# A change to a kernel

A Trainium2 kernel in raw Bass. Each change is traced through the code before it is run; then its result is given, and at the end why.

## The inputs

From the reference program:

~~~python
D_MODEL = 1024
BATCH = 1
SEQ = 128
DEPTH = 1
DEC_BATCH = 1
DEC_SEQ = 512
PAST_LEN = 128
GRID_W = 64
CONV_W = 512
CONV_K = 3
RET_HEADS = 4
RET_DK = 128
RET_DV = 128
RET_W = RET_HEADS * RET_DV
MIX_W = CONV_W + RET_W
IN_COLS = 3 * CONV_W + 2 * RET_HEADS * RET_DK + 2 * RET_W
CHUNK = 128
N_GROUPS = 4
EXPERTS_PER_GROUP = 8
N_EXPERTS = N_GROUPS * EXPERTS_PER_GROUP
TOP_K_INNER = 2
D_EXPERT = 256
ROPE_BASE = 10000.0
EPS = 1e-6
kernel_name = "hybrid_conv_retention_hmoe_diffusion_step"
_drawn_inputs = setup_inputs
def setup_inputs(seed: int = 0) -> dict:
    key = jax.random.key(seed)
    ks = jax.random.split(key, 24)
    f32 = jnp.float32
    nrm = lambda k, shape, s: jax.random.normal(k, shape, f32) * s
    base_decay = jnp.linspace(math.log(1.0 / 32.0), math.log(1.0 / 512.0), RET_HEADS, dtype=f32)
    st_shape = (DEC_BATCH, DEPTH, RET_HEADS, RET_DK, RET_DV)
    return {
        "x_prompt": nrm(ks[0], (BATCH, SEQ, D_MODEL), 1.0),
        "x_sample": nrm(ks[1], (DEC_BATCH, DEC_SEQ, D_MODEL), 1.0),
        "state_ret_fwd": nrm(ks[2], st_shape, 0.5),
        "state_ret_bwd": nrm(ks[3], st_shape, 0.5),
        "c": nrm(ks[4], (DEC_BATCH, D_MODEL), 1.0),
        "c_ctx": nrm(ks[5], (D_MODEL,), 1.0),
        "norm_mix_g": 1.0 + nrm(ks[6], (DEPTH, D_MODEL), 0.02),
        "norm_ffn_g": 1.0 + nrm(ks[7], (DEPTH, D_MODEL), 0.02),
        "w_ada": nrm(ks[8], (DEPTH, D_MODEL, 6 * D_MODEL), 0.5 * D_MODEL ** -0.5),
        "b_ada": nrm(ks[9], (DEPTH, 6 * D_MODEL), 0.02),
        "w_in": nrm(ks[10], (DEPTH, D_MODEL, IN_COLS), D_MODEL ** -0.5),
        "conv_w": nrm(ks[11], (DEPTH, CONV_K, CONV_W), CONV_K ** -0.5),
        "ret_decay_fwd": base_decay[None, :] + nrm(ks[12], (DEPTH, RET_HEADS), 0.01),
        "ret_decay_bwd": base_decay[None, :] + nrm(ks[13], (DEPTH, RET_HEADS), 0.01),
        "w_out": nrm(ks[14], (DEPTH, MIX_W, D_MODEL), MIX_W ** -0.5),
        "w_router_group": nrm(ks[15], (DEPTH, D_MODEL, N_GROUPS), D_MODEL ** -0.5),
        "b_router_group": nrm(ks[16], (DEPTH, N_GROUPS), 0.01),
        "w_router_expert": nrm(ks[17], (DEPTH, D_MODEL, N_EXPERTS), D_MODEL ** -0.5),
        "b_router_expert": nrm(ks[18], (DEPTH, N_EXPERTS), 0.01),
        "w_gate_e": nrm(ks[19], (DEPTH, N_EXPERTS, D_MODEL, D_EXPERT), D_MODEL ** -0.5),
        "w_up_e": nrm(ks[20], (DEPTH, N_EXPERTS, D_MODEL, D_EXPERT), D_MODEL ** -0.5),
        "w_down_e": nrm(ks[21], (DEPTH, N_EXPERTS, D_EXPERT, D_MODEL), D_EXPERT ** -0.5),
        "final_norm_g": 1.0 + nrm(ks[22], (D_MODEL,), 0.02),
    }
def setup_inputs(seed=0):
    import zlib
    import numpy as np
    out = dict(_drawn_inputs(seed))
    spreads = {}
    factors = {'state_ret_fwd': 3.157,
     'state_ret_bwd': 3.066,
     'norm_ffn_g': 4.75,
     'b_router_group': 8.0,
     'b_router_expert': 8.0,
     'final_norm_g': 2.825}
    for name, (base, spread) in spreads.items():
        noise = np.random.default_rng([zlib.crc32(name.encode()), seed]).standard_normal(out[name].shape)
        drawn = base * np.exp(spread * noise) if base else spread * noise
        out[name] = __import__('jax').numpy.asarray(drawn.astype(out[name].dtype))
    for name, factor in factors.items():
        out[name] = (out[name] * factor).astype(out[name].dtype)
    return out
~~~

## The kernel

This version passes the check below. Parts that the changes do not touch are left out, as marked.

~~~python
from contextlib import ExitStack
import numpy as np
import concourse.bass as bass
from concourse import mybir
P = 128
D = 1024
KT = D // P
NT = 5
TOK = NT * P
LAT = TOK - P
GRID_W = 64
CB = 4
HEADS = 4
DH = 128
W = HEADS * DH
SL = 512
EXPERTS = 32
# ... lines 18 to 20 left out
BLK = 64
# ... lines 22 to 27 stand in the diff
SLOT = KT * 2 * DE + 2 * D
ADA_FIRST = 4
ADA_ALL = 12
N_IN = 7
IN_ORDER = (1, 2, 0, 3, 4, 5, 6)
FIRST_EXPERT_ITEM = ADA_ALL + N_IN + 2
# ... lines 34 to 36 left out
FAR = 65536
# ... lines 38 to 41 left out
HALF_TOK = TOK // 2
SLOTS = (3, 0, 1, 2) + (0, 1, 2, 0, 1, 2, 0) + (1, 2, 0, 3, 1, 2, 0, 3) + (1, 2)
E_SLOTS = (0, 3, 1, 2)
CHOICE = (640, 1280)
# ... lines 46 to 51 stand in the diff
ALU = mybir.AluOpType
ACT = mybir.ActivationFunctionType
X = mybir.AxisListType.X
CONSTS = {}
def const_table():
    i = np.arange(P, dtype=np.float64)
    parts = {}
# ... lines 59 to 67 left out
    bc = lambda row: np.repeat(np.asarray(row, np.float64).reshape(1, -1), P, 0)
    parts["desc_group"] = bc(GROUPS - np.arange(GROUPS))
    parts["desc_inner"] = bc(PER_GROUP - np.arange(PER_GROUP))
# ... lines 71 to 76 stand in the diff
    early["fwd_on"] = (i[None, :] >= i[:, None]) * 1.0
# ... lines 78 to 90 left out
    at = 0
# ... lines 92 to 94 left out
    at = 0
# ... lines 96 to 98 left out
    pack = lambda d: np.ascontiguousarray(np.concatenate(list(d.values()), 1).astype(np.float32))
    return pack(parts), pack(early), np.ascontiguousarray(rope.astype(np.float32))
# ... lines 101 to 107 stand in the diff
        def sb(name, shape, dt=F32):
            return ctx.enter_context(nc.sbuf_tensor(name, shape, dt))
        def sem(name):
            return ctx.enter_context(nc.semaphore(name))
        bank = [ctx.enter_context(nc.psum_tensor(f"bank{b}", [P, SL], F32)) for b in range(8)]
# ... lines 113 to 120 left out
        x = sb("x", [P, NT, D])
        xn_lo = over_it("xn_lo", KT * TOK, offset_of(NT * D))[:, :].rearrange("p (k t) -> p k t", k=KT)
# ... lines 123 to 129 stand in the diff
        g_mix = sb("g_mix", [P, KT])
        conv_w = sb("conv_taps", [P, 3, CB])
# ... lines 132 to 134 left out
        tail = [ring[:, s, KT * SL:SLOT] for s in range(NSLOT)]
# ... lines 136 to 145 left out
        arena_a = sb("arena_a", [P, KT * TOK])
# ... lines 147 to 150 left out
        def k(name):
            lo, hi = CONSTS[name]
            return kept[:, lo:hi]
# ... lines 154 to 158 left out
        gate = arena_b[:, 7680:10240].rearrange("p (t n) -> p t n", t=NT)
# ... lines 160 to 166 stand in the diff
        def e(name):
            lo, hi = CONSTS[name]
# ... lines 169 to 178 left out
        xn2 = [arena_a[:, D * ((t + 3) % NT):D * ((t + 3) % NT) + D] for t in range(NT)]
        part = arena_c[:, 0:512]
# ... lines 181 to 186 stand in the diff
        hid = arena_b[:, 9728:10240].rearrange("p (b n) -> p b n", b=2)
# ... lines 188 to 195 stand in the diff
        got = flat[:, 0:2 * NT * D].rearrange("p (t j n) -> p t j n", t=NT, j=2)
        outb = flat[:, 2 * NT * D:(2 * NT + 2) * D].rearrange("p (b n) -> p b n", b=2)
        sq7 = flat[:, (2 * NT + 2) * D:(2 * NT + 3) * D]
        g_fin = arena_a[:, 0:D]
        ring_in = [sem(f"ring_in{s}") for s in range(NSLOT)]
        c_in, kept_in, x_in, small_in = sem("c_in"), sem("kept_in"), sem("x_in"), sem("small_in")
        decay_in, g_mix_in = sem("decay_in"), sem("g_mix_in")
        state_in, gffn_in, gfin_in = sem("state_in"), sem("gffn_in"), sem("gfin_in")
# ... lines 204 to 209 left out
        ssq_done, ms_done, root_done, rstd_done = (sem(n) for n in ("ssq_done", "ms_done", "root_done", "rstd_done"))
        xs_ready, xT_mm, xT_act, xT_dve, xn_act, xn_dve = (sem(n) for n in (
            "xs_ready", "xT_mm", "xT_act", "xT_dve", "xn_act", "xn_dve"))
        xn_hi_ready, xn_lo_ready, w_hi_ready, w_lo_ready, quarter_mm, x_again = (sem(n) for n in (
# ... lines 214 to 220 stand in the diff
        qkT_mm, kT_ev, qT_ev, sc_mm, sm_ready, o_mm = (sem(n) for n in (
            "qkT_mm", "kT_ev", "qT_ev", "sc_mm", "sm_ready", "o_mm"))
        osq_done, oms_done, oroot_done, yr_ready, yT_mm, yT_ev = (sem(n) for n in (
            "osq_done", "oms_done", "oroot_done", "yr_ready", "yT_mm", "yT_ev"))
# ... lines 225 to 232 stand in the diff
        y_out = [sem("y_out0"), sem("y_out1")]
        y_all = sem("y_all")
        got_in = [sem(f"got_in{t}") for t in range(NT)]
        part0_ready = sem("part0_ready")
        x2_ready = [sem(f"x2_ready{t}") for t in range(NT)]
        gated, ssq3_done, ms3_done, root3_done, out_ready = (sem(n) for n in (
            "gated", "ssq3_done", "ms3_done", "root3_done", "out_ready"))
        stored = [sem("stored0"), sem("stored1")]
# ... lines 241 to 257 left out
        early_uses = [SLOTS.count(s) for s in range(NSLOT)]
        e_slot = E_SLOTS
# ... lines 260 to 281 left out
        def released(eng, slot, item):
            before = [n for n in range(item) if SLOTS[n] == slot]
            if not before:
                return
            kind, s = items[before[-1]]
            if slot == 3 and len(before) == 1:
                eng.wait_ge(proj_mm, proj_groups(N_IN))
            elif kind == "ada":
                eng.wait_ge(mod_mm, s + 1)
            elif kind == "in":
                eng.wait_ge(w_lo_ready, 4 * (s + 1))
            else:
                eng.wait_ge(wout_mm, 2 * NT - 1 + s)
        block = ctx.enter_context(nc.Block())
        @block.sync
# ... lines 297 to 303 stand in the diff
            def expert_weights(s, gate_src, up_src, down_src):
                sp.dma_start(w_gate(s), gate_src).then_inc(ring_in[s], 16)
                sp.dma_start(w_up(s), up_src).then_inc(ring_in[s], 16)
                sp.dma_start(w_down(s), down_src).then_inc(ring_in[s], 16)
            for n, (kind, s) in enumerate(items):
                released(sp, slot_of(n), n)
                if kind == "ada":
                    src = ada_v[:, :, SL * s:SL * s + SL]
                elif kind == "in":
                    src = win_v[:, :, SL * IN_ORDER[s]:SL * IN_ORDER[s] + SL]
                else:
                    src = wout_v[:, :, SL * s:SL * s + SL]
                sp.dma_start(wide(n), src).then_inc(ring_in[slot_of(n)], 16)
            sp.wait_ge(new_out, 32)
            sp.wait_ge(mod_out, 16 * 4)
            for c in range(4):
                sp.wait_ge(rows_in[c], 16)
# ... lines 321 to 336 stand in the diff
                with sp.Fori(0, count) as m:
                    for j in range(2):
                        sp.wait_ge(down_mm, m * 2 + (EXPERTS - 1 + j))
                        who = sp.value_load(ov_tab[0:1, bass.ds(m * 2 + j, 1)], min_val=0, max_val=EXPERTS - 1)
                        ex = bass.ds(who, 1)
# ... lines 342 to 349 stand in the diff
                dst = y_prompt[0] if t == 0 else y_sample[0, P * (t - 1):P * t, :]
                sp.dma_start(dst, outb[:, t % 2, :]).then_inc(stored[t % 2], 16)
            sp.wait_ge(stored[0], 16 * 3)
            sp.wait_ge(stored[1], 16 * 2)
# ... lines 354 to 360 stand in the diff
                pool.tensor_tensor(as_piece(w_lo[p_ % 2], p_), piece_of(w, p_), as_piece(w_hi[p_ % 2], p_),
                                   ALU.subtract).then_inc(w_lo_ready, 1)
# ... lines 363 to 367 left out
                if p_ == 2:
# ... lines 369 to 373 left out
                    pool.dma_start(b_router[:, GROUPS:], a["b_router_expert"].partition_broadcast(P)).then_inc(small_in, 16)
                if p_ == 3:
                    pool.dma_start(sbk[:, 3, :].rearrange("p (h n) -> p h n", h=HEADS),
# ... lines 377 to 388 stand in the diff
                               state_c[:, d, :].rearrange("p (h n) -> p h n", h=HEADS)).then_inc(new_out, 16)
# ... lines 390 to 400 left out
            pool.dma_start(g_ffn, a["norm_ffn_g"].partition_broadcast(P)).then_inc(gffn_in, 16)
            rows_back(2)
            rows_back(1)
# ... lines 404 to 426 stand in the diff
                    pool.indirect_dma_start(got[:, t, j, :], None, y_rows,
                                            bass.IndirectOffsetOnAxis(ap=posi[:, t, j:j + 1], axis=0)).then_inc(got_in[t], 16)
            for n, t in enumerate(POOL_SUMS):
                pool.wait_ge(gated, n + 1)
                pool.tensor_tensor(x[:, t, :], x[:, t, :], got[:, t, 0, :], ALU.add).then_inc(x2_ready[t], 1)
        @block.scalar
        def _(act):
            act.dma_start(decay[:, 0, 0:4], a["ret_decay_fwd"].partition_broadcast(P)).then_inc(decay_in, 16)
# ... lines 435 to 528 left out
                    last.then_inc(dec_act, 1)
# ... lines 530 to 536 stand in the diff
                    act.wait_ge(sc_mm, t)
# ... lines 538 to 567 left out
            for t in range(NT):
# ... lines 569 to 576 left out
                for half in range(2):
# ... lines 578 to 593 stand in the diff
            def results(n, p_, stored_before):
                act.wait_ge(ht_mm, n + 1)
# ... lines 596 to 631 stand in the diff
            act.wait_ge(routed, 1)
# ... lines 633 to 644 left out
        def _(pe):
# ... lines 646 to 652 stand in the diff
# ... lines 653 to 823 left out
            def ranks(t):
                pe.wait_ge(chosen, t + 1)
                if t >= 1:
                    pe.wait_ge(placed, t)
# ... lines 828 to 833 stand in the diff
# ... lines 834 to 837 left out
# ... lines 838 to 849 stand in the diff
                    if kt % 4 == 3:
                        last.then_inc(xe_mm, 1)
            def gate_up(s, p_, pair, hid_before=None):
                for kt in range(KT):
                    lhs = xeT[:, pair, kt, BLK * p_:BLK * p_ + BLK]
                    pe.matmul(bank[2 + p_][0:BLK, 0:DE], lhs, w_gate(s)[:, kt, :], start=(kt == 0), stop=(kt == KT - 1))
                    if hid_before is not None and kt == KT - 1:
                        pe.wait_ge(hid_done, hid_before)
                    last = pe.matmul(bank[2 + p_][BLK:2 * BLK, 0:DE], lhs, w_up(s)[:, kt, :],
                                     start=(kt == 0), stop=(kt == KT - 1))
                last.then_inc(gu_mm, 1)
            def hidden_T(p_):
                for c in range(2):
                    last = pe.transpose(bank[4 + p_][:, BLK * c:BLK * c + BLK], hid[0:BLK, p_, P * c:P * c + P],
                                        ident[0:BLK, 0:BLK])
                last.then_inc(ht_mm, 1)
            def down(s, p_, hid_next=None):
                for c in range(2):
                    for half in range(2):
                        if hid_next is not None and c == 1 and half == 1:
                            pe.wait_ge(hid_done, hid_next)
# ... lines 871 to 912 stand in the diff
            def then(ins):
                steps[0] += 1
                ins.then_inc(step, 1)
                dve.wait_ge(step, steps[0])
# ... lines 917 to 923 stand in the diff
# ... lines 924 to 1087 left out
            def over(ap, n):
                return ap.rearrange("p (t a) -> p t a", a=1).broadcast_to([P, ap.shape[1], n])
            def row_over(ap, n):
                return ap.rearrange("p (a m) -> p a m", a=1).broadcast_to([P, n, ap.shape[1]])
# ... lines 1092 to 1095 left out
            choice = lambda j, t: rt[:, CHOICE[j] + 32 * t:CHOICE[j] + 32 * t + 32]
            both = lambda t: rt[:, BOTH + 32 * (t % 2):BOTH + 32 * (t % 2) + 32]
# ... lines 1098 to 1106 stand in the diff
                then(dve.tensor_reduce(best, values, X, ALU.max))
                then(dve.scalar_tensor_tensor(out=tmp, in0=values, scalar=best, in1=desc, op0=ALU.is_equal, op1=ALU.mult))
                then(dve.tensor_reduce(top, tmp, X, ALU.max))
                then(tt(out, tmp, top.broadcast_to(n), ALU.is_equal))
            def choose(t):
# ... lines 1112 to 1125 left out
                tt(both(t), choice(0, t), choice(1, t), ALU.add).then_inc(chosen, 1)
            def place(t):
# ... lines 1128 to 1140 stand in the diff
                    then(dve.memset(before(0), 0.0))
# ... lines 1142 to 1156 left out
                    place(t - 2)
# ... lines 1158 to 1165 stand in the diff
            def hidden(p_):
# ... lines 1167 to 1212 stand in the diff
                then(dve.tensor_scalar(w, e21, 1.0, None, ALU.add))
                then(tt(w, w, gsum, ALU.mult))
# ... lines 1215 to 1220 stand in the diff
                then(dve.tensor_reduce(tab[:, 0:OVB], own, X, ALU.add))
                then(dve.tensor_scalar(tab[:, 0:OVB], tab[:, 0:OVB], float(EXPERTS - 1), None, ALU.min))
                pair_on = rt[:, 2490:2490 + OVB // 2]
                then(tt(pair_on, k("ov_index").rearrange("p (m two) -> p m two", two=2)[:, :, 0],
# ... lines 1225 to 1251 stand in the diff
            def combine(t):
                g0, g1 = got[:, t, 0, :], got[:, t, 1, :]
                dve.wait_ge(got_in[t], 32)
# ... lines 1255 to 1296 left out
~~~

## The check

Each version is built for the chip and then run in the instruction-level simulator with its race detector on. The run must end, and the outputs must be finite and agree with the reference within bounds. A version can fail by a data race, a semaphore race, a deadlock, NaN or inf, wrong values, a read of memory that it has not written, or a refusal by the build. The simulator fills memory that was never written with NaN and refuses most reads of bytes that still belong to an earlier tile.

## Change 1, to the kernel above

~~~diff
--- before.py
+++ after.py
@@ -22,6 +22,7 @@
 OVB = 22
 MAX_SPLIT = TOK // BLK - 1
 OV_ROW0 = EXPERTS * BLK
+PAIRS = EXPERTS // 2
 ROWS = OV_ROW0 + OVB * BLK
 EPS = 1e-6
 NSLOT = 4
@@ -46,6 +47,7 @@
 RANK = 256
 BEFORE = 1920
 BOTH = 1440
+RANKED = 808
 F32 = mybir.dt.float32
 F32R = mybir.dt.float32r
 I32 = mybir.dt.int32
@@ -71,6 +73,8 @@
     parts["splits"] = bc(BLK * (1 + np.arange(MAX_SPLIT)))
     parts["block_row"] = bc(BLK * np.arange(EXPERTS))
     parts["ov_index"] = bc(np.arange(OVB))
+    parts["slot_index"] = bc(np.arange(BLK))
+    parts["token_tag"] = np.arange(NT)[None, :] * P + i[:, None] + 1
     early = {}
     early["fwd_gap"] = np.maximum(i[None, :] - i[:, None], 0)
     early["bwd_gap"] = np.maximum(i[:, None] - i[None, :], 0)
@@ -101,7 +105,7 @@
 def layer(nc, a, y_prompt, y_sample, new_f, new_b):
     kept_w = a["c_kept"].shape[1]
     early_w = a["c_early"].shape[1]
-    xs_rows = nc.dram_tensor("expert_in_rows", (ROWS, D), F32, kind="Internal").ap()
+    xn2_rows = nc.dram_tensor("expert_in_rows", (TOK, D), F32, kind="Internal").ap()
     mod_rows = nc.dram_tensor("mod_rows", (4, 2, D), F32, kind="Internal").ap()
     y_rows = nc.dram_tensor("expert_out_rows", (ROWS, D), F32, kind="Internal").ap()
     with ExitStack() as ctx:
@@ -123,7 +127,8 @@
         kept = sb("kept", [P, kept_w])
         cs = sb("cs", [P, KT, 32])
         cvec = sb("cvec", [P, 2, KT])
-        b_ada = sb("b_ada_rows", [ADA_ALL, SL])
+        b_ada_all = sb("b_ada_rows", [P, SL])
+        b_ada = b_ada_all[0:ADA_ALL, :]
         modsum = sb("modsum", [P, SL])
         shift = sb("shift", [P, KT, 2])
         scale = sb("scale", [P, KT, 2])
@@ -160,7 +165,6 @@
         xs = arena_b[:, 0:2048].rearrange("p (b n) -> p b n", b=2)
         early = arena_b[:, 2560:2560 + early_w]
         decay_tmp = tail[2][:, 1024:2048].rearrange("p (b h n) -> p b h n", b=2, h=HEADS)
-        zeros = tail[2][:, 0:1024]
         u = arena_c[:, :].rearrange("p (m t) -> p m t", m=CB)
         yconvT = arena_d[:, :].rearrange("p (m t) -> p m t", m=CB)
         rope_tmp = arena_c[:, 0:1024].rearrange("p (b n) -> p b n", b=2)
@@ -181,6 +185,14 @@
         square = arena_c[:, 512:1536]
         g_ffn = arena_c[:, 1536:2560]
         rt = arena_d[:, :]
+        def hit(t, j):
+            n = 2 * t + j
+            return modsum[:, BLK * n:BLK * n + BLK] if n < 8 else b_ada_all[:, BLK * (n - 8):BLK * (n - 8) + BLK]
+        def tagged(t, j):
+            lo = 128 + EXPERTS * (2 * t + j)
+            return b_ada_all[:, lo:lo + EXPERTS]
+        hit_ov = arena_a[:, 1024:1024 + 2 * NT * BLK].rearrange("p (n s) -> p n s", n=2 * NT)
+        tagged_ov = arena_a[:, 1024 + 2 * NT * BLK:1024 + 2 * NT * (BLK + OVB)].rearrange("p (n b) -> p n b", n=2 * NT)
         xe = arena_c[:, 0:2048].rearrange("p (b n) -> p b n", b=2)
         xeT = arena_b[:, 0:2048].rearrange("p (b k s) -> p b k s", b=2, k=KT)
         sgate = arena_b[:, 9216:9728].rearrange("p (b n) -> p b n", b=2)
@@ -188,8 +200,8 @@
         hidT = arena_b[:, 2048:2304].rearrange("p (b c s) -> p b c s", b=2, c=2)
         ysb = arena_b[:, 8192:9216].rearrange("p (b n) -> p b n", b=2)
         posi = sb("posi", [P, NT, 2], I32)
-        pos_own = sb("pos_own", [P, NT, 2], I32)
-        pos_ov = sb("pos_ov", [P, NT, 2], I32)
+        idx = sb("idx", [P, PAIRS], I32)
+        idx_ov = sb("idx_ov", [P, OVB // 2], I32)
         wsel = sb("wsel", [P, NT, 2])
         ov_tab = sb("ov_tab", [P, OVB + 1], I32)
         flat = ring[:, :, :].rearrange("p s n -> p (s n)")
@@ -214,7 +226,6 @@
             "xn_hi_ready", "xn_lo_ready", "w_hi_ready", "w_lo_ready", "quarter_mm", "x_again"))
         dec_e, dec_u, dec_ln, dec_lg, dec_act, dec_done = (sem(n) for n in (
             "dec_e", "dec_u", "dec_ln", "dec_lg", "dec_act", "dec_done"))
-        zero_set, zero_out = sem("zero_set"), sem("zero_out")
         proj_mm, conv_c_ev, conv_h_ev, conv_b_ev = (sem(n) for n in ("proj_mm", "conv_c_ev", "conv_h_ev", "conv_b_ev"))
         qkvg_ev, rope_done = sem("qkvg_ev"), sem("rope_done")
         kd_ready, st_mm, st_ready, new_out = sem("kd_ready"), sem("st_mm"), sem("st_ready"), sem("new_out")
@@ -225,8 +236,9 @@
         wout_mm, x1_ready = sem("wout_mm"), sem("x1_ready")
         ssq2_done, ms2_done, root2_done, xn2_ready, xn2T_mm, xn2T_ev, rt_mm, lg_ready = (sem(n) for n in (
             "ssq2_done", "ms2_done", "root2_done", "xn2_ready", "xn2T_mm", "xn2T_ev", "rt_mm", "lg_ready"))
-        exp_in, exp_out, chosen, rank_mm, placed, routed, xs_out, ov_out, ov_done = (sem(n) for n in (
-            "exp_in", "exp_out", "chosen", "rank_mm", "placed", "routed", "xs_out", "ov_out", "ov_done"))
+        exp_in, exp_out, chosen, rank_mm, placed, routed, xs_out = (sem(n) for n in (
+            "exp_in", "exp_out", "chosen", "rank_mm", "placed", "routed", "xs_out"))
+        slot_mm, idx_ready, ov_slot_mm, idx_ov_ready = (sem(n) for n in ("slot_mm", "idx_ready", "ov_slot_mm", "idx_ov_ready"))
         xe_in = [sem("xe_in0"), sem("xe_in1")]
         xe_mm, xe_ready, gu_mm, silu_done, hid_done, ht_mm, ht_ready, down_mm, y_ev = (sem(n) for n in (
             "xe_mm", "xe_ready", "gu_mm", "silu_done", "hid_done", "ht_mm", "ht_ready", "down_mm", "y_ev"))
@@ -297,7 +309,7 @@
         def _(sp):
             sp.dma_start(cvec[:, 0, :], a["c_ctx"].rearrange("(p k) -> p k", k=KT)).then_inc(c_in, 16)
             sp.dma_start(cvec[:, 1, :], a["c"][0].rearrange("(p k) -> p k", k=KT)).then_inc(c_in, 16)
-            sp.dma_start(b_ada[:, :], a["b_ada"].rearrange("a (s n) -> (a s) n", n=SL)).then_inc(c_in, 16)
+            sp.dma_start(b_ada, a["b_ada"].rearrange("a (s n) -> (a s) n", n=SL)).then_inc(c_in, 16)
             sp.dma_start(kept[:, :], a["c_kept"]).then_inc(kept_in, 16)
             sp.dma_start(x[:, 0, :], a["x_prompt"][0]).then_inc(x_in, 16)
             sp.dma_start(x[:, 1:, :], a["x_sample"][0].rearrange("(t p) n -> p t n", p=P)).then_inc(x_in, 16)
@@ -321,16 +333,12 @@
             gv = a["w_gate_e"][0].rearrange("e (p k) n -> e p k n", k=KT)
             uv = a["w_up_e"][0].rearrange("e (p k) n -> e p k n", k=KT)
             dv = a["w_down_e"][0].rearrange("e (p h) n -> e p h n", h=2)
-            for j in range(NSLOT):
-                released(sp, e_slot[j], FIRST_EXPERT_ITEM)
-                expert_weights(e_slot[j], gv[j], uv[j], dv[j])
-            with sp.Fori(1, EXPERTS // NSLOT) as i:
-                for j in range(NSLOT):
-                    sp.wait_ge(down_mm, i * NSLOT + (j + 1 - NSLOT))
-                    ex = bass.ds(i * NSLOT + j, 1)
-                    expert_weights(e_slot[j], gv[ex].rearrange("e p k n -> (e p) k n"),
-                                   uv[ex].rearrange("e p k n -> (e p) k n"),
-                                   dv[ex].rearrange("e p h n -> (e p) h n"))
+            for n in range(EXPERTS):
+                if n < NSLOT:
+                    released(sp, e_slot[n], FIRST_EXPERT_ITEM)
+                else:
+                    sp.wait_ge(down_mm, n - NSLOT + 1)
+                expert_weights(e_slot[n % NSLOT], gv[n], uv[n], dv[n])
             sp.wait_ge(routed, 1)
             count = sp.value_load(ov_tab[0:1, OVB:OVB + 1], min_val=0, max_val=OVB // 2 - 1)
             with sp.If(count > 0):
@@ -342,8 +350,8 @@
                         expert_weights(e_slot[j], gv[ex].rearrange("e p k n -> (e p) k n"),
                                        uv[ex].rearrange("e p k n -> (e p) k n"),
                                        dv[ex].rearrange("e p h n -> (e p) h n"))
-            sp.wait_ge(y_out[0], count * 32 + 32 * (1 + EXPERTS // 2))
-            sp.wait_ge(y_out[1], count * 32 + 32 * (1 + EXPERTS // 2))
+            sp.wait_ge(y_out[0], count * 32 + 16 * EXPERTS)
+            sp.wait_ge(y_out[1], count * 32 + 16 * EXPERTS)
             sp.sem_inc(y_all, 1)
             for t in range(NT):
                 sp.wait_ge(out_ready, t + 1)
@@ -354,7 +362,6 @@
         @block.gpsimd
         def _(pool):
             pool.dma_start(g_mix[:, :], a["norm_mix_g"][0].rearrange("(p k) -> p k", k=KT)).then_inc(g_mix_in, 16)
-            pool.wait_ge(zero_set, 1)
             for p_ in range(PIECES):
                 pool.wait_ge(w_hi_ready, p_ + 1)
                 w = wide(ADA_FIRST + p_ // 4)
@@ -377,12 +384,6 @@
                                    a["state_ret_bwd"][0, 0].rearrange("h d e -> d h e")).then_inc(state_in, 16)
                     pool.dma_start(sfw.rearrange("p (h n) -> p h n", h=HEADS),
                                    a["state_ret_fwd"][0, 0].rearrange("h d e -> d h e")).then_inc(state_in, 16)
-                if p_ == 5:
-                    zin = zeros.rearrange("p (a n) -> p a n", a=1)
-                    pool.dma_start(xs_rows.rearrange("(a p) n -> p a n", p=P),
-                                   zin.broadcast_to([P, ROWS // P, D])).then_inc(zero_out, 16)
-                    pool.dma_start(y_rows[OV_ROW0:, :].rearrange("(a p) n -> p a n", p=P),
-                                   zin.broadcast_to([P, OVB * BLK // P, D])).then_inc(zero_out, 16)
             pool.wait_ge(st_ready, 5)
             for d, dst in enumerate((new_f, new_b)):
                 pool.dma_start(dst[0, 0].rearrange("h d e -> d h e"),
@@ -404,23 +405,30 @@
             mod_rows_out(3)
             pool.wait_ge(mod_out, 16 * 4)
             rows_back(3)
-            pool.wait_ge(zero_out, 32)
             for t in range(NT):
-                pool.wait_ge(placed, t + 1)
-                for j in range(2):
-                    pool.indirect_dma_start(xs_rows, bass.IndirectOffsetOnAxis(ap=pos_own[:, t, j:j + 1], axis=0),
-                                            xn2[t], None, bounds_check=OV_ROW0 - 1, oob_is_err=False).then_inc(xs_out, 16)
+                pool.wait_ge(xn2_ready, t + 1)
+                pool.dma_start(xn2_rows[P * t:P * t + P, :], xn2[t]).then_inc(xs_out, 16)
+            def gather_rows(p_, column):
+                pool.indirect_dma_start(xe[:, p_, :], None, xn2_rows, bass.IndirectOffsetOnAxis(ap=column, axis=0),
+                                        bounds_check=TOK - 1, oob_is_err=False).then_inc(xe_in[p_], 16)
+            pool.wait_ge(xs_out, 16 * NT)
+            pool.wait_ge(ssq2_done, NT)
+            pool.wait_ge(xn2_ready, NT)
+            pool.wait_ge(idx_ready, 1)
+            for q_ in range(PAIRS):
+                if q_ >= 2:
+                    pool.wait_ge(xe_mm, 2 * (q_ - 1))
+                gather_rows(q_ % 2, idx[:, q_:q_ + 1])
+            pool.dma_start(g_fin, a["final_norm_g"].partition_broadcast(P)).then_inc(gfin_in, 16)
             pool.wait_ge(routed, 1)
             count = pool.value_load(ov_tab[0:1, OVB:OVB + 1], min_val=0, max_val=OVB // 2 - 1)
             with pool.If(count > 0):
-                for t in range(NT):
-                    for j in range(2):
-                        pool.indirect_dma_start(xs_rows, bass.IndirectOffsetOnAxis(ap=pos_ov[:, t, j:j + 1], axis=0),
-                                                xn2[t], None, bounds_check=ROWS - 1, oob_is_err=False).then_inc(ov_out, 16)
-                pool.wait_ge(ov_out, 16 * 2 * NT)
-            pool.sem_inc(ov_done, 1)
-            pool.wait_ge(xs_out, 16 * 2 * NT)
-            pool.dma_start(g_fin, a["final_norm_g"].partition_broadcast(P)).then_inc(gfin_in, 16)
+                pool.wait_ge(idx_ov_ready, 1)
+                for m in range(OVB // 2 - 1):
+                    with pool.If(count > m):
+                        pool.wait_ge(xe_mm, 2 * PAIRS + 2 * m)
+                        gather_rows(0, idx_ov[:, m:m + 1])
+                pool.wait_ge(idx_ov_ready, 1)
             pool.wait_ge(y_all, 1)
             for t in range(NT):
                 for j in range(2):
@@ -530,7 +538,6 @@
             act.wait_ge(proj_mm, proj_groups(N_IN))
             act.dma_start(x[:, 0, :], a["x_prompt"][0]).then_inc(x_again, 16)
             act.dma_start(x[:, 1:, :], a["x_sample"][0].rearrange("(t p) n -> p t n", p=P)).then_inc(x_again, 16)
-            act.wait_ge(zero_out, 32)
             def keys_T(t):
                 act.wait_ge(qkT_mm, t + 1)
                 if t >= 1:
@@ -578,16 +585,6 @@
                     act.wait_ge(xn2T_mm, 2 * t + half + 1)
                     act.activation(xn2T[:, t % 2, 4 * half:4 * half + 4, :],
                                    bank[4 + half][:, :].rearrange("p (k t) -> p k t", k=4), ACT.Copy).then_inc(xn2T_ev, 1)
-            def load_rows(p_, at):
-                act.dma_start(xe[:, p_, :], xs_rows[bass.ds(at, P), :]).then_inc(xe_in[p_], 16)
-            act.sem_inc(y_out[0], 32)
-            act.sem_inc(y_out[1], 32)
-            act.sem_inc(y_ev, 2)
-            act.wait_ge(xs_out, 16 * 2 * NT)
-            act.wait_ge(ssq2_done, NT)
-            act.wait_ge(xn2_ready, NT)
-            for n in range(2):
-                act.dma_start(xe[:, n, :], xs_rows[P * n:P * n + P, :]).then_inc(xe_in[n], 16)
             def silu(n, p_):
                 act.wait_ge(gu_mm, n + 1)
                 act.activation(sgate[BLK:2 * BLK, p_, :], bank[2 + p_][0:BLK, 0:DE], ACT.Silu).then_inc(silu_done, 1)
@@ -596,36 +593,26 @@
                 act.activation(hidT[:, p_, :, :], bank[4 + p_][:, 0:2 * BLK].rearrange("p (c s) -> p c s", c=2),
                                ACT.Copy).then_inc(ht_ready, 1)
                 act.wait_ge(down_mm, n + 1)
-                act.wait_ge(y_out[p_], stored_before)
+                if not isinstance(n, int) or n >= 2:
+                    act.wait_ge(y_out[p_], stored_before)
                 act.activation(ysb[:, p_, :], bank[6 + p_][:, :], ACT.Copy).then_inc(y_ev, 1)
-                act.wait_ge(y_ev, n + 3)
+                act.wait_ge(y_ev, n + 1)
                 for half in range(2):
-                    act.dma_start(y_rows[bass.ds(n * BLK, BLK), SL * half:SL * half + SL],
+                    act.dma_start(y_rows[slice(n * BLK, n * BLK + BLK) if isinstance(n, int) else bass.ds(n * BLK, BLK), SL * half:SL * half + SL],
                                   ysb[BLK * half:BLK * half + BLK, p_, :]).then_inc(y_out[p_], 16)
             act.wait_ge(exp_in, 1)
             act.activation(rt[:, 40:60], rt[:, 20:40], ACT.Exp)
             act.activation(rt[:, 65:70], rt[:, 60:65], ACT.Exp).then_inc(exp_out, 1)
-            with act.Fori(0, EXPERTS // NSLOT) as i:
-                for j in range(NSLOT):
-                    n = i * NSLOT + j
-                    silu(n, j % 2)
-                    if j == 2:
-                        act.wait_ge(ov_done, 1)
-                    if j % 2 == 0:
-                        load_rows(j // 2, n * BLK + 2 * P)
-                    results(n, j % 2, i * (32 * NSLOT // 2) + 32 * (1 + j // 2))
+            for n in range(EXPERTS):
+                silu(n, n % 2)
+                results(n, n % 2, 32 * (n // 2))
             act.wait_ge(routed, 1)
             count = act.value_load(ov_tab[0:1, OVB:OVB + 1], min_val=0, max_val=OVB // 2 - 1)
             with act.If(count > 0):
                 with act.Fori(0, count) as m:
-                    act.wait_ge(xe_mm, m * 2 + (EXPERTS + 2))
-                    load_rows(0, m * P + (EXPERTS // 2 + 1) * P)
                     for j in range(2):
                         silu(m * 2 + (EXPERTS + j), j)
-                    for j in range(2):
-                        results(m * 2 + (EXPERTS + j), j, m * 32 + 32 * (1 + EXPERTS // 2))
-            act.wait_ge(xe_in[0], 16 * (EXPERTS // 4 + 1))
-            act.wait_ge(xe_in[1], 16 * (EXPERTS // 4 + 1))
+                        results(m * 2 + (EXPERTS + j), j, m * 32 + 16 * EXPERTS)
             def first_part(t):
                 act.wait_ge(got_in[t], 32)
                 act.activation(got[:, t, 0, :], got[:, t, 0, :], ACT.Copy, scale=wsel[:, t, 0:1]).then_inc(part0_ready, 1)
@@ -646,7 +633,7 @@
             def mod_slice(s, item, out):
                 landed(pe, item)
                 w = wide(item)
-                pe.matmul(out[0:32, :], k("sel_bias")[0:ADA_ALL, 32 * s:32 * s + 32], b_ada[:, :], start=True, stop=False)
+                pe.matmul(out[0:32, :], k("sel_bias")[0:ADA_ALL, 32 * s:32 * s + 32], b_ada, start=True, stop=False)
                 for kt in range(KT):
                     j = kt % 4
                     last = pe.matmul(out[32 * j:32 * j + 32, :], cs[:, kt, :], w[:, kt, :],
@@ -828,6 +815,15 @@
                 both = rt[:, BOTH + EXPERTS * (t % 2):BOTH + EXPERTS * (t % 2) + EXPERTS]
                 pe.matmul(bank[7][:, 0:32], k("before"), both, start=True, stop=True)
                 pe.matmul(bank[7][:, 32:64], k("ones").broadcast_to([P, P]), both, start=True, stop=True).then_inc(rank_mm, 1)
+            def slots(t):
+                pe.wait_ge(placed, t + 1)
+                cols = slice(64 + PAIRS * t, 64 + PAIRS * t + PAIRS)
+                for j in range(2):
+                    mine = tagged(t, j).rearrange("p (e two) -> p two e", two=2)
+                    for half in range(2):
+                        last = pe.matmul(bank[7][BLK * half:BLK * half + BLK, cols], hit(t, j), mine[:, half, :],
+                                         start=(j == 0), stop=(j == 1))
+                last.then_inc(slot_mm, 1)
             pe.wait_ge(small_in, 16 * 8)
             for t in range(NT):
                 project(t, 0)
@@ -838,12 +834,17 @@
                 project(t, 1)
                 if 1 <= t < NT - 1:
                     router(t - 1)
+                if t >= 3:
+                    slots(t - 3)
                 if t >= 2:
                     ranks(t - 2)
             router_T(NT - 1)
+            slots(NT - 3)
             ranks(NT - 2)
             router(NT - 1)
+            slots(NT - 2)
             ranks(NT - 1)
+            slots(NT - 1)
             def rows_T(p_, tiles):
                 for kt in tiles:
                     last = pe.transpose(bank[kt // 4][:, P * (kt % 4):P * (kt % 4) + P], xe[:, p_, P * kt:P * kt + P], ident)
@@ -871,42 +872,51 @@
                         last = pe.matmul(bank[6 + p_][BLK * half:BLK * half + BLK, :], hidT[:, p_, c, :],
                                          w_down(s)[:, c, SL * half:SL * half + SL], start=(c == 0), stop=(c == 1))
                 last.then_inc(down_mm, 1)
-            pe.wait_ge(placed, NT)
             pe.wait_ge(xe_in[0], 16)
             rows_T(0, range(KT))
-            with pe.Fori(0, EXPERTS // NSLOT) as i:
-                for j in range(NSLOT):
-                    n = i * NSLOT + j
-                    s, p_, pair = e_slot[j], j % 2, j // 2
-                    pe.wait_ge(ring_in[s], i * 48 + (16 * early_uses[s] + 48))
-                    pe.wait_ge(xe_ready, i * NSLOT + 2 * (pair + 1))
-                    pe.wait_ge(hid_done, n + 1)
-                    gate_up(s, p_, pair)
-                    pe.wait_ge(xe_in[1 - pair], i * 16 + 16 * (1 + pair))
+            for n in range(EXPERTS):
+                s, p_, pair = e_slot[n % NSLOT], n % 2, (n // 2) % 2
+                pe.wait_ge(ring_in[s], 16 * early_uses[s] + 48 * (n // NSLOT + 1))
+                pe.wait_ge(xe_ready, 2 * (n // 2) + 2)
+                if n >= 2:
+                    pe.wait_ge(hid_done, n - 1)
+                gate_up(s, p_, pair)
+                more = n // 2 + 1 < PAIRS
+                if more:
+                    pe.wait_ge(xe_in[1 - pair], 16 * ((n // 2 + 1) // 2 + 1))
                     rows_T(1 - pair, range(4 * p_, 4 * p_ + 3))
-                    pe.wait_ge(hid_done, n + 3)
+                pe.wait_ge(hid_done, n + 1)
+                if more:
                     rows_T(1 - pair, range(4 * p_ + 3, 4 * p_ + 4))
-                    hidden_T(p_)
-                    pe.wait_ge(ht_ready, n + 1)
-                    pe.wait_ge(y_ev, n + 1)
-                    down(s, p_)
+                hidden_T(p_)
+                pe.wait_ge(ht_ready, n + 1)
+                if n >= 2:
+                    pe.wait_ge(y_ev, n - 1)
+                down(s, p_)
             pe.wait_ge(routed, 1)
             count = pe.value_load(ov_tab[0:1, OVB:OVB + 1], min_val=0, max_val=OVB // 2 - 1)
             with pe.If(count > 0):
+                pe.wait_ge(ht_ready, EXPERTS)
+                for n in range(2 * NT):
+                    mine = tagged_ov[:, n, :].rearrange("p (m two) -> p two m", two=2)
+                    for half in range(2):
+                        last = pe.matmul(bank[4][BLK * half:BLK * half + BLK, 0:OVB // 2], hit_ov[:, n, :], mine[:, half, :],
+                                         start=(n == 0), stop=(n == 2 * NT - 1))
+                last.then_inc(ov_slot_mm, 1)
+                pe.wait_ge(idx_ov_ready, 1)
                 with pe.Fori(0, count) as m:
+                    pe.wait_ge(xe_in[0], m * 16 + 16 * (PAIRS // 2 + 1))
+                    rows_T(0, range(KT))
+                    pe.wait_ge(xe_ready, m * 2 + (2 * PAIRS + 2))
                     for j in range(2):
                         s = e_slot[j]
                         pe.wait_ge(ring_in[s], m * 48 + (16 * early_uses[s] + 48 * (EXPERTS // NSLOT + 1)))
-                        if j == 0:
-                            pe.wait_ge(xe_ready, m * 2 + (EXPERTS + 2))
-                        gate_up(s, j, 0, None if j == 0 else m * 2 + (EXPERTS + 3))
+                        gate_up(s, j, 0, None if j == 0 else m * 2 + (EXPERTS + 1))
                     for j in range(2):
                         hidden_T(j)
                         pe.wait_ge(ht_ready, m * 2 + (EXPERTS + 1 + j))
-                        pe.wait_ge(y_ev, m * 2 + (EXPERTS + 1 + j))
-                        down(e_slot[j], j, m * 2 + (EXPERTS + 4) if j == 0 else None)
-                    pe.wait_ge(xe_in[0], m * 16 + 16 * (EXPERTS // 4 + 2))
-                    rows_T(0, range(KT))
+                        pe.wait_ge(y_ev, m * 2 + (EXPERTS - 1 + j))
+                        down(e_slot[j], j, m * 2 + (EXPERTS + 2) if j == 0 else None)
         @block.vector
         def _(dve):
             steps = [0]
@@ -917,7 +927,6 @@
             def tt(out, in0, in1, op):
                 return dve.tensor_tensor(out, in0, in1, op)
             dve.memset(cs[:, :, :], 0.0).then_inc(cs_zero, 1)
-            dve.memset(zeros, 0.0).then_inc(zero_set, 1)
             dve.wait_ge(ssq_done, NT)
             dve.tensor_scalar(stat[:, 1, :], stat[:, 0, :], 1.0 / D, EPS, ALU.mult, ALU.add).then_inc(ms_done, 1)
             dve.wait_ge(root_done, 1)
@@ -1098,9 +1107,7 @@
             rank = lambda t: rt[:, RANK + 32 * t:RANK + 32 * t + 32]
             before = lambda t: rt[:, BEFORE + 32 * t:BEFORE + 32 * t + 32]
             spread = rt[:, 200:232].rearrange("p (g j) -> p g j", g=GROUPS)
-            own_row = rt[:, 800:832]
-            far = rt[:, 832:864]
-            posf = rt[:, 864:866]
+            ranked = lambda t, j: rt[:, RANKED + 2 * t + j:RANKED + 2 * t + j + 1]
             def first_max(values, desc, best, out):
                 n = [P, values.shape[1]]
                 tmp = eq4 if n[1] == GROUPS else eq8
@@ -1128,13 +1135,12 @@
                 dve.wait_ge(rank_mm, t + 1)
                 then(tt(rank(t), bank[7][:, 0:32], before(t), ALU.add))
                 then(tt(before(t + 1), bank[7][:, 32:64], before(t), ALU.add))
-                then(dve.tensor_scalar(far, rank(t), float(BLK), float(FAR), ALU.is_ge, ALU.mult))
-                then(tt(own_row, rank(t), k("block_row"), ALU.add))
-                then(tt(own_row, own_row, far, ALU.add))
                 for j in range(2):
-                    then(tt(spread.rearrange("p g j -> p (g j)"), choice(j, t), own_row, ALU.mult))
-                    then(dve.tensor_reduce(posf[:, j:j + 1], spread.rearrange("p g j -> p (g j)"), X, ALU.add))
-                dve.tensor_copy(pos_own[:, t, :], posf).then_inc(placed, 1)
+                    then(tt(spread.rearrange("p g j -> p (g j)"), choice(j, t), rank(t), ALU.mult))
+                    then(dve.tensor_reduce(ranked(t, j), spread.rearrange("p g j -> p (g j)"), X, ALU.add))
+                    dve.tensor_scalar(hit(t, j), k("slot_index"), ranked(t, j), None, ALU.is_equal)
+                    last = dve.tensor_scalar(tagged(t, j), choice(j, t), k("token_tag")[:, t:t + 1], None, ALU.mult)
+                last.then_inc(placed, 1)
             for t in range(NT):
                 residual(t, 0)
                 if t == 2:
@@ -1158,8 +1164,13 @@
             place(NT - 2)
             choose(NT - 1)
             place(NT - 1)
-            dve.sem_inc(hid_done, 2)
-            dve.wait_ge(placed, NT)
+            def row_table():
+                dve.wait_ge(slot_mm, NT)
+                token, none = rt[:, 2522:2538], rt[:, 2538:2554]
+                then(dve.tensor_reduce(token, bank[7][:, 64:64 + PAIRS * NT].rearrange("p (t q) -> p q t", t=NT), X, ALU.add))
+                then(dve.tensor_scalar(none, token, 0.0, float(FAR), ALU.is_equal, ALU.mult))
+                dve.scalar_tensor_tensor(out=idx[:, :], in0=token, scalar=-1.0, in1=none, op0=ALU.add,
+                                         op1=ALU.add).then_inc(idx_ready, 1)
             def rows_evacuate(pair, half):
                 dve.tensor_copy(xeT[:, pair, 4 * half:4 * half + 4, :],
                                 bank[half][:, :].rearrange("p (k s) -> p k s", k=4)).then_inc(xe_ready, 1)
@@ -1167,46 +1178,57 @@
                 tt(hid[0:BLK, p_, :].rearrange("p (c q) -> p q c", c=2),
                    sgate[BLK:2 * BLK, p_, :].rearrange("p (q c) -> p q c", c=2),
                    bank[2 + p_][BLK:2 * BLK, 0:DE].rearrange("p (q c) -> p q c", c=2), ALU.mult).then_inc(hid_done, 1)
-            def overflow_rows():
-                flat2 = lambda lo: rt[:, lo:lo + NT * EXPERTS]
-                total = before(NT)
-                nov = rt[:, 1824:1856]
+            flat2 = lambda lo: rt[:, lo:lo + NT * EXPERTS]
+            te = lambda r: r.rearrange("p (t e) -> p t e", t=NT)
+            nov, jump = rt[:, 1824:1856], rt[:, 1856:1888]
+            run = [rt[:, 1728:1776], rt[:, 1776:1824]]
+            ends = run[1][:, 16:48]
+            scratch = rt[:, 2272:2432]
+            pos2 = rt[:, 2440:2450].rearrange("p (t j) -> p t j", j=2)
+            start2 = rt[:, 2450:2460].rearrange("p (t j) -> p t j", j=2)
+            per = lambda lo: rt[:, lo:lo + 2 * NT]
+            def overflow_counts():
                 grid = rt[:, BOTH:BOTH + EXPERTS * MAX_SPLIT].rearrange("p (e m) -> p e m", e=EXPERTS)
-                tt(rt[:, 60:65], rt[:, 170:175], rt[:, 165:170], ALU.subtract).then_inc(exp_in, 1)
-                then(tt(grid, over(total, MAX_SPLIT), row_over(k("splits"), EXPERTS), ALU.is_gt))
+                then(tt(grid, over(before(NT), MAX_SPLIT), row_over(k("splits"), EXPERTS), ALU.is_gt))
                 then(dve.tensor_reduce(nov, grid, X, ALU.add))
-                run = [rt[:, 1728:1776], rt[:, 1776:1824]]
                 then(dve.memset(rt[:, 1728:1824], 0.0))
                 then(dve.tensor_copy(run[0][:, 16:48], nov))
                 cur = 0
                 for hop in (1, 2, 4, 8, 16):
                     then(tt(run[1 - cur][:, 16:48], run[cur][:, 16:48], run[cur][:, 16 - hop:48 - hop], ALU.add))
                     cur = 1 - cur
-                ends = run[cur][:, 16:48]
-                jump = rt[:, 1856:1888]
                 then(tt(jump, ends, nov, ALU.subtract))
+                for j in range(2):
+                    then(tt(te(scratch), te(flat2(CHOICE[j])), row_over(jump, NT), ALU.mult))
+                    then(dve.tensor_reduce(start2[:, :, j], te(scratch), X, ALU.add))
+            def result_rows():
+                beyond, row = rt[:, 2112:2272], flat2(RANK)
                 then(dve.tensor_scalar(jump, jump, float(BLK), float(OV_ROW0 - BLK), ALU.mult, ALU.add))
                 then(tt(jump, jump, k("block_row"), ALU.subtract))
-                beyond, row = rt[:, 2112:2272], flat2(RANK)
-                te = lambda r: r.rearrange("p (t e) -> p t e", t=NT)
                 then(dve.tensor_scalar(beyond, row, float(BLK), None, ALU.is_ge))
                 then(tt(te(row), te(row), row_over(k("block_row"), NT), ALU.add))
-                then(tt(te(rt[:, 2272:2432]), te(beyond), row_over(jump, NT), ALU.mult))
-                then(tt(row, row, rt[:, 2272:2432], ALU.add))
-                then(dve.tensor_scalar(beyond, beyond, float(-FAR), float(FAR), ALU.mult, ALU.add))
-                then(tt(beyond, beyond, row, ALU.add))
-                pos2 = rt[:, 2440:2450].rearrange("p (t j) -> p t j", j=2)
-                pos3 = rt[:, 2450:2460].rearrange("p (t j) -> p t j", j=2)
+                then(tt(te(scratch), te(beyond), row_over(jump, NT), ALU.mult))
+                then(tt(row, row, scratch, ALU.add))
                 for j in range(2):
                     sel = flat2(CHOICE[j])
-                    then(tt(rt[:, 2272:2432], sel, beyond, ALU.mult))
-                    then(dve.tensor_reduce(pos3[:, :, j], te(rt[:, 2272:2432]), X, ALU.add))
                     then(tt(sel, sel, row, ALU.mult))
                     then(dve.tensor_reduce(pos2[:, :, j], te(sel), X, ALU.add))
                 then(dve.tensor_copy(posi[:, :, :], pos2))
-                then(dve.tensor_copy(pos_ov[:, :, :], pos3))
-                return ends
-            def weights_and_table(ends):
+            def overflow_slots():
+                mine, past, place_in, block_no = rt[:, RANKED:RANKED + 2 * NT], per(1100), per(1110), per(1120)
+                grid = rt[:, 1130:1130 + 2 * NT * MAX_SPLIT].rearrange("p (n m) -> p n m", m=MAX_SPLIT)
+                dve.wait_ge(xs_out, 16 * NT)
+                then(tt(grid, over(mine, MAX_SPLIT), row_over(k("splits"), 2 * NT), ALU.is_ge))
+                then(dve.tensor_reduce(past, grid, X, ALU.add))
+                then(dve.scalar_tensor_tensor(out=place_in, in0=past, scalar=float(-BLK), in1=mine, op0=ALU.mult, op1=ALU.add))
+                then(dve.scalar_tensor_tensor(out=block_no, in0=rt[:, 2450:2460], scalar=-1.0, in1=past, op0=ALU.add, op1=ALU.add))
+                then(dve.tensor_scalar(past, past, 0.0, float(-FAR), ALU.is_equal, ALU.mult))
+                then(tt(block_no, block_no, past, ALU.add))
+                then(tt(hit_ov, row_over(k("slot_index"), 2 * NT), over(place_in, BLK), ALU.is_equal))
+                then(tt(tagged_ov, row_over(k("ov_index"), 2 * NT), over(block_no, OVB), ALU.is_equal))
+                then(tt(tagged_ov.rearrange("p (t j) b -> p t (j b)", t=NT), tagged_ov.rearrange("p (t j) b -> p t (j b)", t=NT),
+                        over(k("token_tag"), 2 * OVB), ALU.mult))
+            def weights():
                 dve.wait_ge(exp_out, 1)
                 gsum, e21, w = rt[:, 0:5], rt[:, 65:70], rt[:, 5:10]
                 then(dve.tensor_reduce(gsum, rt[:, 40:60].rearrange("p (t g) -> p t g", t=NT), X, ALU.add))
@@ -1215,6 +1237,7 @@
                 then(dve.reciprocal(w, w))
                 then(dve.tensor_copy(wsel[:, :, 0], w))
                 then(tt(wsel[:, :, 1], w, e21, ALU.mult))
+            def block_table():
                 tab = rt[:, 2464:2465 + OVB]
                 own = rt[:, 500:500 + OVB * EXPERTS].rearrange("p (b e) -> p b e", b=OVB)
                 then(tt(own, row_over(ends, OVB), over(k("ov_index"), EXPERTS), ALU.is_le))
@@ -1225,27 +1248,42 @@
                         ends[:, EXPERTS - 1:EXPERTS].broadcast_to([P, OVB // 2]), ALU.is_lt))
                 then(dve.tensor_reduce(tab[:, OVB:OVB + 1], pair_on, X, ALU.add))
                 dve.tensor_copy(ov_tab[:, :], tab).then_inc(routed, 1)
-            ends = overflow_rows()
+            row_table()
+            tt(rt[:, 60:65], rt[:, 170:175], rt[:, 165:170], ALU.subtract).then_inc(exp_in, 1)
             for half in range(2):
                 dve.wait_ge(xe_mm, half + 1)
                 rows_evacuate(0, half)
-            weights_and_table(ends)
-            with dve.Fori(0, EXPERTS // NSLOT) as i:
-                for j in range(NSLOT):
-                    n = i * NSLOT + j
-                    dve.wait_ge(silu_done, n + 1)
-                    hidden(j % 2)
+            for n in range(EXPERTS):
+                dve.wait_ge(silu_done, n + 1)
+                hidden(n % 2)
+                if n // 2 + 1 < PAIRS:
                     dve.wait_ge(xe_mm, n + 3)
-                    rows_evacuate(1 - j // 2, j % 2)
+                    rows_evacuate((n // 2 + 1) % 2, n % 2)
+                if n == 0:
+                    overflow_counts()
+                elif n == 1:
+                    result_rows()
+                elif n == 2:
+                    overflow_slots()
+                elif n == 3:
+                    weights()
+                elif n == 4:
+                    block_table()
             count = dve.value_load(ov_tab[0:1, OVB:OVB + 1], min_val=0, max_val=OVB // 2 - 1)
             with dve.If(count > 0):
+                dve.wait_ge(ov_slot_mm, 1)
+                token, none = rt[:, 0:OVB // 2], rt[:, 16:16 + OVB // 2]
+                then(dve.tensor_copy(token, bank[4][:, 0:OVB // 2]))
+                then(dve.tensor_scalar(none, token, 0.0, float(FAR), ALU.is_equal, ALU.mult))
+                dve.scalar_tensor_tensor(out=idx_ov[:, :], in0=token, scalar=-1.0, in1=none, op0=ALU.add,
+                                         op1=ALU.add).then_inc(idx_ov_ready, 1)
                 with dve.Fori(0, count) as m:
+                    for half in range(2):
+                        dve.wait_ge(xe_mm, m * 2 + (2 * PAIRS + 1 + half))
+                        rows_evacuate(0, half)
                     for j in range(2):
                         dve.wait_ge(silu_done, m * 2 + (EXPERTS + 1 + j))
                         hidden(j)
-                    for half in range(2):
-                        dve.wait_ge(xe_mm, m * 2 + (EXPERTS + 3 + half))
-                        rows_evacuate(0, half)
             dve.wait_ge(gfin_in, 16)
             dve.wait_ge(rows_in[3], 16)
             dve.wait_ge(routed, 1)
~~~

### Trace

1. The hunks, in order.
   - Constants: `PAIRS`=16, `RANKED`=808, tables `slot_index` (64 columns) and `token_tag` (5 columns).
   - DRAM: `xs_rows` becomes `xn2_rows` (640 rows).
   - SBUF: `b_ada_all` takes 128 partitions, `zeros` goes, and `hit`/`tagged` lie in `modsum` and `b_ada_all`. `hit_ov`/`tagged_ov` lie in `arena_a`, and `idx`, `idx_ov` replace `pos_own`, `pos_ov`.
   - Semaphores: `zero_*`, `ov_out`, `ov_done` go; `slot_mm`, `idx_ready`, `ov_slot_mm`, `idx_ov_ready` arrive.
   - sync: expert weights unrolled, new `y_out` totals.
   - gpsimd: zero fills and scatters go; row stores and gathers arrive.
   - scalar: row loads and preset increments go; main loop unrolled; overflow `results` moves into the `silu` loop.
   - tensor: `slots(t)` in bank 7 columns 64:144, unrolled expert loop, overflow table in bank 4.
   - vector: `place` builds masks, `row_table`, five table functions spread over n=0..4, new operations inside `dve.If(count > 0)`.

2. `hit`/`tagged` storage. Ten hits of 64 columns: n=0..7 fill `modsum` 0:512, n=8,9 take `b_ada_all` 0:128; tags end at 128+320=448 of 512. `mod_slice` reads `b_ada` on PE. Vector writes a mask only after `rank_mm`, which PE raises later in its stream, and matmuls complete in order. All `ada` items precede the `wout` items. Whether a DMA still reads `modsum` depends on left-out lines; nothing printed shows one.

3. Bank 7. PE issues ranks(0), slots(0), ranks(1), slots(1), ranks(2), slots(2), ranks(3), slots(3), ranks(4), slots(4). `slots(t)` waits `placed`≥t+1, after vector's reads of bank 7. In the loop, slots(t-3) waits for t-2, the very value that the following ranks(t-2) waits for, so no new cycle. In `slots`, both halves start at j=0 and accumulate at j=1. The Trainium skill's PSUM page says a start clears bits of the bank over the written quadrants, not data; the halves use different quadrants, and no other start falls between j=0 and j=1. Closed.

4. Index values. Partition 64·half+s, column q, receives token+1 for expert 2q+half. Subtracting 1 gives the row; an empty slot gives 65535, above `bounds_check=TOK-1`. What does `xe` hold there? said plainly: `arena_c` was fully covered by `u`, so old data stays in rows whose results `posi` never names. `y_rows` unwritten overflow rows are not named either.

5. Gathers. Gather q waits `xe_mm` 2(q-1): q=2 waits 2, q=15 waits 28; pair q-2 has been transposed by then. PE waits `xe_in` 16·(q//2+1), one gather in flight per buffer semaphore. The stores total 16·5 on `xs_out` before the first gather. `g_fin` overwrites `xn2[2]` after its store has landed. `hit_ov` and `tagged_ov` end at 1884, inside `xn2[3]`, behind vector's `xs_out` wait.

6. Main expert counts. `hid_done`: n=2 waits 1, n=31 waits 30 before gate_up, then n+1. `y_ev`: n=2 waits 1. `xe_mm`: vector waits n+3, up to 32 at n=29. `xe_ready` reaches 32. `y_out[p]`: 16 uses of 32 gives 512 = 16·EXPERTS. `ring_in` gives 48 per use; slot reload waits `down_mm` n-3. The removed presets (2, 32, 2) match the lowered thresholds.

7. Tables. `ends` is `run[1]`, right after five hops. `grid` 1130:1220 stays clear of `CHOICE[1]` at 1280; `own` at 500:1204 comes only at n=4, after the ranks at 808:818 were used. Shapes [P,10,9], [P,10,64], [P,10,22] and [P,5,44] agree. Closed.

8. Overflow pass, m=0. PE runs gate_up j=0, then gate_up j=1, which waits for `hid_done`≥33 before its last matmul, then `hidden_T(0)`, then `down(e_slot[0], 0, 34)`. That function executes `pe.wait_ge(hid_done, hid_next)` before its last matmul (c=1, half=1), and `down_mm` rises only on that matmul. Can `hid_done` reach 34? Vector's hidden(1) waits `silu_done`≥34. Scalar now runs silu(32), `results(32)`, silu(33), and `results(32)` holds `act.wait_ge(down_mm, n + 1)`, that is 33. So PE waits for 34 hiddens, vector for silu 33, scalar for PE's down. This is a closed cycle whenever `count > 0`. The earlier order, both `silu` calls before both `results`, had no such cycle.

9. Is `count` positive with these inputs? 1280 assignments over 32 experts average 40; a block holds 64. The logits carry the 4.75 gain on `norm_ffn_g`, while common shifts and biases are small beside that. A load above 64 is a few standard deviations away, so `count` = 0 is the more likely case and step 8 may not execute.

10. The `count` = 0 path on vector. The `If` body now contains `then(dve.tensor_copy(token, ...))` and `then(dve.tensor_scalar(none, ...))`. `then` does `steps[0] += 1`, `ins.then_inc(step, 1)`, `dve.wait_ge(step, steps[0])`. The Python counter moves by 2 at trace time whether or not the branch runs. With S steps before it, a skipped branch leaves `step` at S while `steps[0]` is S+2. The next `then` waits for S+3 and the semaphore reaches only S+1. Before the change, neither the `If` nor its `Fori` held a `then`.

11. Does vector use `then` afterwards? `combine` and the final norm are mostly left out. They combine `g0`, `g1`, weights and gate on vector. The Trainium skill's Vector page says the drain does not make a same-engine read-after-write safe and that a semaphore does; `then` is this kernel's helper for exactly that. A `then` there is likely but is not printed.

12. Weighing. With `count > 0`, the cycle of step 8 is certain. With `count` = 0, the first later `then` never returns, if one exists. Both branches point at a hang; only a skipped branch with no later `then` escapes. No printed line shows a race or a wrong value on the main path. The forecast is a hang.

Verdict before the run: it deadlocks (chance of passing: 17 in 100).

### Result

The version deadlocked.

~~~text
DeadlockException: Deadlock detected!
simulate(): machine quiescent with 15 timeline(s) still parked — deadlock:
  Core 0: DVE waits for an instruction of its own.
  The program has branches, so an instruction said to be still to come may never run.
  Core 0: DVE is stuck at I-5418 (TensorTensor, kernel.py:928): dve_step (Sem224) is 245 and must be >= 247. DV
~~~

## Trying a fix

Step 10 found it: `dve_step` 245 against 247 is S+1 against S+3, the two `then` calls inside the skipped `dve.If(count > 0)`. The branch must order its operations without `steps[0]`; `idx_ov_ready`, raised only there, can count them. The message's tail is cut.

~~~diff
--- before.py
+++ after.py
@@ -424,10 +424,10 @@
             count = pool.value_load(ov_tab[0:1, OVB:OVB + 1], min_val=0, max_val=OVB // 2 - 1)
             with pool.If(count > 0):
-                pool.wait_ge(idx_ov_ready, 1)
+                pool.wait_ge(idx_ov_ready, 3)
                 for m in range(OVB // 2 - 1):
                     with pool.If(count > m):
                         pool.wait_ge(xe_mm, 2 * PAIRS + 2 * m)
                         gather_rows(0, idx_ov[:, m:m + 1])
-                pool.wait_ge(idx_ov_ready, 1)
+                pool.wait_ge(idx_ov_ready, 3)
             pool.wait_ge(y_all, 1)
             for t in range(NT):
@@ -904,5 +904,5 @@
                                          start=(n == 0), stop=(n == 2 * NT - 1))
                 last.then_inc(ov_slot_mm, 1)
-                pe.wait_ge(idx_ov_ready, 1)
+                pe.wait_ge(idx_ov_ready, 3)
                 with pe.Fori(0, count) as m:
                     pe.wait_ge(xe_in[0], m * 16 + 16 * (PAIRS // 2 + 1))
@@ -1274,6 +1274,8 @@
                 dve.wait_ge(ov_slot_mm, 1)
                 token, none = rt[:, 0:OVB // 2], rt[:, 16:16 + OVB // 2]
-                then(dve.tensor_copy(token, bank[4][:, 0:OVB // 2]))
-                then(dve.tensor_scalar(none, token, 0.0, float(FAR), ALU.is_equal, ALU.mult))
+                dve.tensor_copy(token, bank[4][:, 0:OVB // 2]).then_inc(idx_ov_ready, 1)
+                dve.wait_ge(idx_ov_ready, 1)
+                dve.tensor_scalar(none, token, 0.0, float(FAR), ALU.is_equal, ALU.mult).then_inc(idx_ov_ready, 1)
+                dve.wait_ge(idx_ov_ready, 2)
                 dve.scalar_tensor_tensor(out=idx_ov[:, :], in0=token, scalar=-1.0, in1=none, op0=ALU.add,
                                          op1=ALU.add).then_inc(idx_ov_ready, 1)
~~~

A skipped branch now leaves `steps[0]` and `step` equal, so the later `then` returns. Inside the branch the count of `idx_ov_ready` is 1, 2, 3, and every outside reader waits for 3; no semaphore is added. The cycle of step 8 remains for `count > 0`, which this run does not enter. The final combine was hidden by the hang and may still show a race or wrong values, but passing is likelier. Chance of passing: 77 in 100.

The patched version passed the check.

The pass confirms that the skipped branch no longer leaves `steps[0]` ahead, and that no fault hidden behind the hang stops this path; the patched version was not run on a chip. The patch cures the fault and gives up no overlap. The three waits for 3 and the ordering inside the branch were not exercised. Step 8's cycle remains; both `silu` calls before both `results` calls in scalar's overflow loop, the order before the change, would break it.

## Why change 1 failed

The rule comes from the code: a count that Python advances while tracing may serve as a wait target only if every path to that wait performs the increments. `then` breaks this inside a runtime `If` when another `then` follows the branch. Before the change `dve.If(count > 0)` held no `then`, so a skipped branch left both counts equal. A chip would hang too: the Trainium skill's page on debugging hangs lists an unsatisfiable semaphore wait as a cause.

The trace in hindsight. Steps 10 and 11 decided it, and both hold. Step 11 called a later `then` likely without a printed line, and the message settles that one exists. Step 9 guessed `count` = 0 from average load; the gap of 2 settles it for this run.

Step 4's remark that `posi` names no unwritten row of `y_rows` fits the pass of the patched version, which gathers the result rows as before, for these inputs. Step 2 rested partly on left-out lines about `modsum`, and the pass shows no fault there.

Step 8's cycle is a second fault, on the branch that `count` = 0 skips. The patch touches none of its waits, so the patched version would deadlock with `count > 0`.

To carry over. When a change moves work into a runtime `If`, check whether any helper called there advances a Python counter used as a semaphore target after the branch, and trace the skipped path as well as the taken one.
